# Reordering of the layer-0 start: modulation columns, normalised chunks and the first four input projections, with a new order of the three limb products

A Trainium2 kernel in Tile, reviewed for correctness before it was run.

## The reference

~~~python
import math
import jax, jax.numpy as jnp
from jax import lax
import numpy as np
D_MODEL = 1024
BATCH = 1
SEQ = 256
DEPTH = 2
GRID_W = 64
CTX_LEN = 256
N_FOURIER_GROUPS = 4
FOURIER_GROUP = 128
FOURIER_WIDTH = N_FOURIER_GROUPS * FOURIER_GROUP
N_Q_HEADS = 8
N_KV_HEADS = 2
HEAD_DIM = 64
GROUP = N_Q_HEADS // N_KV_HEADS
ATTN_WIDTH = N_Q_HEADS * HEAD_DIM
KV_WIDTH = N_KV_HEADS * HEAD_DIM
WINDOW = 128
BLOCK = 128
ROPE_BASE = 10000.0
OFF_Q = FOURIER_WIDTH
OFF_K = OFF_Q + ATTN_WIDTH
OFF_V = OFF_K + KV_WIDTH
OFF_G = OFF_V + KV_WIDTH
IN_WIDTH = OFF_G + 2 * D_MODEL
D_FF_DENSE = 2816
N_EXPERTS = 8
TOP_K = 2
D_FF_EXPERT = 3584
N_DENSE = (DEPTH + 1) // 2
N_MOE = DEPTH // 2
N_MOD = 6
EPS = 1e-6
NEG = -1e30
kernel_name = "hybrid_fourier_swa_moe_dit"
def rmsnorm(x, g):
    xf = x.astype(jnp.float32)
    r = lax.rsqrt(jnp.mean(xf * xf, axis=-1, keepdims=True) + EPS)
    return (xf * r).astype(x.dtype) * g
def adaln(cvec, w_mod, b_mod, n_chunks):
    m = jax.nn.silu(cvec) @ w_mod[:, :n_chunks * D_MODEL] + b_mod[:n_chunks * D_MODEL]
    return jnp.split(m, n_chunks, axis=-1)
def modulate(h, shift, scale):
    return h * (1.0 + scale) + shift
def axial_rope_tables(n_rows):
    rows = jnp.broadcast_to(jnp.arange(n_rows)[:, None], (n_rows, GRID_W)).reshape(-1).astype(jnp.float32)
    cols = jnp.broadcast_to(jnp.arange(GRID_W)[None, :], (n_rows, GRID_W)).reshape(-1).astype(jnp.float32)
    n_freq = HEAD_DIM // 4
    inv = ROPE_BASE ** (-jnp.arange(n_freq, dtype=jnp.float32) / n_freq)
    ar = rows[:, None] * inv
    ac = cols[:, None] * inv
    return jnp.cos(ar), jnp.sin(ar), jnp.cos(ac), jnp.sin(ac)
def rope_rotate(x, cos, sin):
    h = x.shape[-1] // 2
    x1, x2 = x[..., :h], x[..., h:]
    c = cos[None, :, None, :].astype(x.dtype)
    s = sin[None, :, None, :].astype(x.dtype)
    return jnp.concatenate([x1 * c - x2 * s, x1 * s + x2 * c], axis=-1)
def axial_rope(x, tabs):
    cr, sr, cc, sc = tabs
    a = HEAD_DIM // 2
    return jnp.concatenate([rope_rotate(x[..., :a], cr, sr), rope_rotate(x[..., a:], cc, sc)], axis=-1)
def fourier_mix(u):
    b, t, _ = u.shape
    ug = u.astype(jnp.float32).reshape(b, t, N_FOURIER_GROUPS, FOURIER_GROUP)
    f = jnp.fft.fft2(ug, axes=(1, 3), norm="ortho").real
    return f.reshape(b, t, FOURIER_WIDTH).astype(u.dtype)
def sink_logits(sink, lead_shape, q_len):
    s = sink.astype(jnp.float32).reshape(N_KV_HEADS, GROUP)[:, :, None, None]
    return jnp.broadcast_to(s, lead_shape + (N_KV_HEADS, GROUP, q_len, 1))
def latent_attention(q, k, v, kc, vc, sink):
    b, t = q.shape[:2]
    nb = t // BLOCK
    scale = HEAD_DIM ** -0.5
    qb = q.reshape(b, nb, BLOCK, N_KV_HEADS, GROUP, HEAD_DIM)
    def band(a):
        ap = jnp.pad(a, ((0, 0), (BLOCK, BLOCK), (0, 0), (0, 0)))
        return jnp.concatenate(
            [ap[:, j * BLOCK:j * BLOCK + t].reshape(b, nb, BLOCK, N_KV_HEADS, HEAD_DIM) for j in range(3)],
            axis=2)
    kb, vb = band(k), band(v)
    s_loc = jnp.einsum('bnqhgd,bnkhd->bnhgqk', qb, kb).astype(jnp.float32) * scale
    qpos = jnp.arange(BLOCK)
    kpos = jnp.arange(3 * BLOCK) - BLOCK
    kabs = (jnp.arange(nb) * BLOCK)[:, None] + kpos[None, :]
    in_win = jnp.abs(kpos[None, :] - qpos[:, None]) <= WINDOW
    valid = in_win[None] & ((kabs >= 0) & (kabs < t))[:, None, :]
    s_loc = jnp.where(valid[None, :, None, None], s_loc, NEG)
    s_ctx = jnp.einsum('bnqhgd,bchd->bnhgqc', qb, kc).astype(jnp.float32) * scale
    s = jnp.concatenate([s_loc, s_ctx, sink_logits(sink, (b, nb), BLOCK)], axis=-1)
    p = jax.nn.softmax(s, axis=-1).astype(v.dtype)
    n_loc = 3 * BLOCK
    n_ctx = kc.shape[1]
    o = (jnp.einsum('bnhgqk,bnkhd->bnqhgd', p[..., :n_loc], vb)
         + jnp.einsum('bnhgqc,bchd->bnqhgd', p[..., n_loc:n_loc + n_ctx], vc))
    return o.reshape(b, t, ATTN_WIDTH)
def context_attention(qc, kc, vc, sink):
    b, c = qc.shape[:2]
    scale = HEAD_DIM ** -0.5
    q = qc.reshape(b, c, N_KV_HEADS, GROUP, HEAD_DIM)
    s = jnp.einsum('bqhgd,bkhd->bhgqk', q, kc).astype(jnp.float32) * scale
    s = jnp.concatenate([s, sink_logits(sink, (b,), c)], axis=-1)
    p = jax.nn.softmax(s, axis=-1).astype(vc.dtype)
    o = jnp.einsum('bhgqk,bkhd->bqhgd', p[..., :c], vc)
    return o.reshape(b, c, ATTN_WIDTH)
def split_heads(a, n_heads):
    return a.reshape(a.shape[:-1] + (n_heads, HEAD_DIM))
def merge_branches(u, o_attn, g_f, g_a, w_f, w_a, w_o):
    y = jax.nn.sigmoid(g_f) * (fourier_mix(u) @ w_f) + jax.nn.sigmoid(g_a) * (o_attn @ w_a)
    return y @ w_o
def swiglu(h, w_g, w_u, w_d):
    return (jax.nn.silu(h @ w_g) * (h @ w_u)) @ w_d
def moe_swiglu(h, w_router, w_g, w_u, w_d):
    shp = h.shape
    t = h.reshape(-1, shp[-1])
    logits = (t @ w_router).astype(jnp.float32)
    topv, topi = lax.top_k(logits, TOP_K)
    wts = jax.nn.softmax(topv, axis=-1)
    combine = jnp.sum(wts[..., None] * jax.nn.one_hot(topi, N_EXPERTS, dtype=jnp.float32), axis=1).astype(h.dtype)
    y = jnp.zeros_like(t)
    for e in range(N_EXPERTS):
        y = y + combine[:, e:e + 1] * swiglu(t, w_g[e], w_u[e], w_d[e])
    return y.reshape(shp)
def setup_inputs(seed: int = 0) -> dict:
    key = jax.random.key(seed)
    ks = jax.random.split(key, 21)
    f32 = jnp.float32
    nrm = lambda k, shp, s: jax.random.normal(k, shp, f32) * s
    D = D_MODEL
    return {
        "x": nrm(ks[0], (BATCH, SEQ, D), 1.0),
        "c": nrm(ks[1], (BATCH, D), 1.0),
        "ctx": nrm(ks[2], (BATCH, CTX_LEN, D), 1.0),
        "c_ctx": nrm(ks[3], (D,), 1.0),
        "w_mod": nrm(ks[4], (DEPTH, D, N_MOD * D), 0.5 * D ** -0.5),
        "b_mod": nrm(ks[5], (DEPTH, N_MOD * D), 0.02),
        "norm1_g": 1.0 + nrm(ks[6], (DEPTH, D), 0.02),
        "norm2_g": 1.0 + nrm(ks[7], (DEPTH, D), 0.02),
        "w_in": nrm(ks[8], (DEPTH, D, IN_WIDTH), D ** -0.5),
        "sink": nrm(ks[9], (DEPTH, N_Q_HEADS), 0.5),
        "w_fourier": nrm(ks[10], (DEPTH, FOURIER_WIDTH, D), FOURIER_WIDTH ** -0.5),
        "w_attn": nrm(ks[11], (DEPTH, ATTN_WIDTH, D), ATTN_WIDTH ** -0.5),
        "w_out": nrm(ks[12], (DEPTH, D, D), D ** -0.5),
        "w_gate_d": nrm(ks[13], (N_DENSE, D, D_FF_DENSE), D ** -0.5),
        "w_up_d": nrm(ks[14], (N_DENSE, D, D_FF_DENSE), D ** -0.5),
        "w_down_d": nrm(ks[15], (N_DENSE, D_FF_DENSE, D), D_FF_DENSE ** -0.5),
        "w_router": nrm(ks[16], (N_MOE, D, N_EXPERTS), D ** -0.5),
        "w_gate_e": nrm(ks[17], (N_MOE, N_EXPERTS, D, D_FF_EXPERT), D ** -0.5),
        "w_up_e": nrm(ks[18], (N_MOE, N_EXPERTS, D, D_FF_EXPERT), D ** -0.5),
        "w_down_e": nrm(ks[19], (N_MOE, N_EXPERTS, D_FF_EXPERT, D), D_FF_EXPERT ** -0.5),
        "final_g": 1.0 + nrm(ks[20], (D,), 0.02),
    }
def reference(x, c, ctx, c_ctx, w_mod, b_mod, norm1_g, norm2_g, w_in, sink, w_fourier, w_attn, w_out,
              w_gate_d, w_up_d, w_down_d, w_router, w_gate_e, w_up_e, w_down_e, final_g):
    xl, xc = x, ctx
    b, t = xl.shape[:2]
    n_rows = t // GRID_W
    tabs = axial_rope_tables(n_rows)
    c_lat = c[:, None, :]
    c_cx = c_ctx[None, None, :]
    for l in range(DEPTH):
        last = l == DEPTH - 1
        sh1, sc1, ga1, sh2, sc2, ga2 = adaln(c_lat, w_mod[l], b_mod[l], N_MOD)
        hl = modulate(rmsnorm(xl, norm1_g[l]), sh1, sc1)
        pl = hl @ w_in[l]
        q = axial_rope(split_heads(pl[..., OFF_Q:OFF_K], N_Q_HEADS), tabs)
        k = axial_rope(split_heads(pl[..., OFF_K:OFF_V], N_KV_HEADS), tabs)
        v = split_heads(pl[..., OFF_V:OFF_G], N_KV_HEADS)
        if last:
            csh1, csc1 = adaln(c_cx, w_mod[l], b_mod[l], 2)
            hc = modulate(rmsnorm(xc, norm1_g[l]), csh1, csc1)
            pkv = hc @ w_in[l][:, OFF_K:OFF_G]
            kc = split_heads(pkv[..., :KV_WIDTH], N_KV_HEADS)
            vc = split_heads(pkv[..., KV_WIDTH:], N_KV_HEADS)
        else:
            csh1, csc1, cga1, csh2, csc2, cga2 = adaln(c_cx, w_mod[l], b_mod[l], N_MOD)
            hc = modulate(rmsnorm(xc, norm1_g[l]), csh1, csc1)
            pc = hc @ w_in[l]
            qc = split_heads(pc[..., OFF_Q:OFF_K], N_Q_HEADS)
            kc = split_heads(pc[..., OFF_K:OFF_V], N_KV_HEADS)
            vc = split_heads(pc[..., OFF_V:OFF_G], N_KV_HEADS)
            oc = context_attention(qc, kc, vc, sink[l])
            yc = merge_branches(pc[..., :OFF_Q], oc, pc[..., OFF_G:OFF_G + D_MODEL], pc[..., OFF_G + D_MODEL:],
                                w_fourier[l], w_attn[l], w_out[l])
        ol = latent_attention(q, k, v, kc, vc, sink[l])
        yl = merge_branches(pl[..., :OFF_Q], ol, pl[..., OFF_G:OFF_G + D_MODEL], pl[..., OFF_G + D_MODEL:],
                            w_fourier[l], w_attn[l], w_out[l])
        xl = xl + ga1 * yl
        hl2 = modulate(rmsnorm(xl, norm2_g[l]), sh2, sc2)
        if l % 2 == 0:
            i = l // 2
            ffn = lambda h: swiglu(h, w_gate_d[i], w_up_d[i], w_down_d[i])
        else:
            i = l // 2
            ffn = lambda h: moe_swiglu(h, w_router[i], w_gate_e[i], w_up_e[i], w_down_e[i])
        xl = xl + ga2 * ffn(hl2)
        if not last:
            xc = xc + cga1 * yc
            hc2 = modulate(rmsnorm(xc, norm2_g[l]), csh2, csc2)
            xc = xc + cga2 * ffn(hc2)
    return rmsnorm(xl, final_g)
_drawn_inputs = setup_inputs
def setup_inputs(seed=0):
    import zlib
    import numpy as np
    out = dict(_drawn_inputs(seed))
    spreads = {}
    factors = {'ctx': 2.942, 'norm1_g': 5.73, 'norm2_g': 4.626, 'sink': 8.0, 'final_g': 2.944}
    for name, (base, spread) in spreads.items():
        noise = np.random.default_rng([zlib.crc32(name.encode()), seed]).standard_normal(out[name].shape)
        drawn = base * np.exp(spread * noise) if base else spread * noise
        out[name] = __import__('jax').numpy.asarray(drawn.astype(out[name].dtype))
    for name, factor in factors.items():
        out[name] = (out[name] * factor).astype(out[name].dtype)
    return out
~~~

## The kernel before

This version passed the check below.

Parts that the change does not touch are left out, as marked.

~~~python
import itertools
from contextlib import ExitStack, nullcontext
import numpy as np
import concourse.bass as bass
import concourse.tile as tile
from concourse import mybir
from concourse._compat import with_exitstack
from concourse.masks import make_identity
F32 = mybir.dt.float32
F32R = mybir.dt.float32r
I32 = mybir.dt.int32
AF = mybir.ActivationFunctionType
OP = mybir.AluOpType
AX = mybir.AxisListType
PSUM = bass.MemoryType.PSUM
D = 1024
KC = D // 128
TL = 256
TC = 256
T2 = TL + TC
GRID_W = 64
NG = 4
NH = 8
NKV = 2
HD = 64
OFF_Q = 512
OFF_K = 1024
OFF_V = 1152
OFF_G = 1280
IN_W = 3328
FF_D = 2816
NE = 8
FF_E = 3584
NMOD = 6
EPS = 1e-6
NEG = -1e30
ROPE_BASE = 10000.0
# ... lines 38 to 54 left out
PACE = ({"attn": 0.75, "mod": 0.3}, {"attn": 0.36, "mod": 0.65})
LAG = (9, 20)
NT_ = 3
NTAB = 2 * 256 + 256 + 1024
FEW = 64
# ... lines 60 to 62 left out
def hybrid_kernel(ctx, tc, x, c, ctx_in, c_ctx, w_mod, b_mod, norm1_g, norm2_g, w_in, sink, w_fourier,
# ... lines 64 to 66 left out
    V, A, P_, G, S = nc.vector, nc.scalar, nc.tensor, nc.gpsimd, nc.sync
# ... lines 68 to 71 left out
    const = ctx.enter_context(tc.tile_pool(name="const", bufs=1))
    rawp = ctx.enter_context(tc.tile_pool(name="raw", bufs=2))
    rA = ctx.enter_context(tc.tile_pool(name="rA", bufs=4))
    hlp = ctx.enter_context(tc.tile_pool(name="hl", bufs=3))
# ... lines 76 to 104 left out
    class Stream:
# ... lines 106 to 118 left out
        def load(self):
# ... lines 120 to 123 left out
            t = pool.tile([128, 8, 256], F32, name="raw", tag=tag)
# ... lines 125 to 130 left out
        def split(self):
# ... lines 132 to 137 left out
            if k == 0:
                self.highs = self.hlp.tile([128, 2, 8, 128], F32R, name="wh", tag="wh", bufs=3)
# ... lines 140 to 143 left out
        def low(self):
# ... lines 145 to 148 left out
            if k == 0:
                self.lows = self.hlp.tile([128, 2, 8, 128], F32R, name="wl", tag="wl", bufs=2)
# ... lines 151 to 157 left out
        def ahead(self):
            self.low()
            while self.split_n < min(self.next + self.look, len(self.halves)):
                self.split()
        def take(self):
            while self.split_n <= self.next:
                self.split()
# ... lines 165 to 169 left out
    def wcols(w, off_rows, n, c0, width):
        return ap_of(w, off_rows * width + c0, [[width, 128], [128 * width, n], [1, 256]])
    def mm3(stream, ps, wh, wl, ks, acts, start=True, stop=True):
        n = len(ks)
        for i, k in enumerate(ks):
# ... lines 175 to 180 left out
    cvec = const.tile([128, KC, 2], F32, name="cvec")
    cld = const.tile([128, 2, KC], F32, name="cld")
    S.dma_start(cld[:, 0, :], ap_of(c, 0, [[KC, 128], [1, KC]]))
    S.dma_start(cld[:, 1, :], ap_of(c_ctx, 0, [[KC, 128], [1, KC]]))
    ident = const.tile([128, 128], F32, name="ident")
    make_identity(nc, ident)
    ones = const.tile([128, 128], F32, name="ones")
    G.memset(ones, 1.0)
    one_col = const.tile([128, 15], F32, name="one_col")
    G.memset(one_col, 0.0)
    G.memset(one_col[:, 7:8], 1.0)
    one_row = const.tile([128, 15], F32R, name="one_row")
    V.tensor_copy(one_row, one_col)
    mhalf = const.tile([128, 4], F32, name="mhalf")
    G.memset(mhalf, -0.5)
    A.activation(cvec.rearrange("p k v -> p v k"), cld, AF.Silu)
    xT = const.tile([128, KC, T2], F32, name="xT")
    mod = [const.tile([128, 48, 2], F32, name=f"mod{l}") for l in range(2)]
    cols = const.tile([128, 128], F32, name="cols")
    A1 = const.tile([128, KC, 2], F32, name="A1")
    A2 = const.tile([128, KC, 2], F32, name="A2")
    ga = const.tile([128, KC, 2], F32, name="ga")
    sink_b = const.tile([128, 16], F32, name="sink_b")
    v4 = const.tile([128, 4], F32, name="v4")
    rstd = const.tile([128, 4], F32, name="rstd")
    ss4 = const.tile([128, 4], F32, name="ss4")
    ssq = const.tile([128, 2, 2], F32, name="ssq")
# ... lines 208 to 210 left out
    def adaln_units(ps_pool, todo, raw_at, nraw, acc_at, nacc, queue, rows=None, may=None, high=None):
        total, first, nv0 = sum(t[2] for t in todo), todo[0], todo[0][2]
        gathered = [0, None]
        def finish(l, u, nv, acc):
            if rows:
                while may and not may():
                    yield
                if gathered[1] is None:
                    gathered[1] = ps_pool.tile([8, 512], F32, name="psr", tag="s", bufs=2)
# ... lines 220 to 234 left out
                if gathered[0] == total:
# ... lines 236 to 239 left out
                    pt = ps_pool.tile([128, 4, nu, nv], F32, name="psm", tag="t", bufs=NT_)
# ... lines 241 to 252 left out
            ps = ps_pool.tile([128, 4, 2], F32, name="psm", tag="t", bufs=NT_)
# ... lines 254 to 313 left out
    def stats(ssum, v, ps_pool):
        ps = ps_pool.tile([128, 2], F32, name="pst", tag="t", bufs=NT_)
# ... lines 316 to 319 left out
    class Norm:
        def __init__(self, scale, shift, ring, dg, ps_pool, limbs=None, keep=None, tb=NT_):
# ... lines 322 to 324 left out
            self.psb = ps_pool.tile([128, 512], F32, name="psb", tag="t", bufs=tb)
# ... lines 326 to 347 left out
        def chunk(self, ch, v):
# ... lines 349 to 354 left out
            if self.keep is not None:
                A.activation(self.keep[:, ch, :], t, AF.Identity, bias=self.shift[:, ch, v:v + 1])
                return
            hh, hl = self.limbs
            A.activation(hh[:, ch, sl], t, AF.Identity, bias=self.shift[:, ch, v:v + 1],
                         scale=self.scale[:, ch, v:v + 1])
            V.tensor_tensor(hl[:, ch, sl], t2, hh[:, ch, sl].bitcast(F32), op=OP.subtract)
    def two(n, nk, acts):
        w = [stream.take(), stream.take()]
        ps = [psA.tile([128, 512], F32, name="psp", tag="mm", bufs=3) for _ in range(2)]
        for k in range(nk):
            ah, al = acts(k)
            for p, (wh, wl) in zip(ps, w):
                P_.matmul(p[:, :n], wh[:, k, :], ah, start=(k == 0), stop=False)
                P_.matmul(p[:, :n], wh[:, k, :], al, start=False, stop=False)
                P_.matmul(p[:, :n], wl[:, k, :], ah, start=False, stop=(k == nk - 1))
                tick()
            if k == nk // 2:
# ... lines 373 to 375 left out
    def tail(nk, acts, done_with, hooks):
        w = [stream.take() for _ in range(3)]
        ps = [psA.tile([128, 512], F32, name="psp", tag="mm", bufs=3) for _ in range(3)]
        n = 0
        for v in range(2):
            sl = slice(v * 256, (v + 1) * 256)
            for i, (wh, wl) in enumerate(w):
                for k in range(nk):
                    ah, al = acts(k)
                    P_.matmul(ps[i][:, sl], wh[:, k, :], ah[:, sl], start=(k == 0), stop=False)
                    P_.matmul(ps[i][:, sl], wh[:, k, :], al[:, sl], start=False, stop=False)
                    P_.matmul(ps[i][:, sl], wl[:, k, :], ah[:, sl], start=False, stop=(k == nk - 1))
                    for f in hooks.get((v, i, k), ()):
                        f()
# ... lines 390 to 393 left out
    def pair(stream, psA, hh, hl, norm=None, hooks={}):
        w = [stream.take(), stream.take()]
        ps = [psA.tile([128, 512], F32, name="psp", tag="mm", bufs=3) for _ in range(2)]
        for v in range(2) if norm else (None,):
            sl = slice(v * 256, (v + 1) * 256) if norm else slice(0, T2)
            for k in range(KC):
# ... lines 400 to 403 left out
                if k >= 6 and v != 0 and stream.split_n < len(stream.halves):
                    stream.split()
                for p, (wh, wl) in zip(ps, w):
                    P_.matmul(p[:, sl], wh[:, k, :], hh[:, k, sl], start=(k == 0), stop=False)
                    P_.matmul(p[:, sl], wl[:, k, :], hh[:, k, sl], start=False, stop=False)
                for p, (wh, wl) in zip(ps, w):
                    P_.matmul(p[:, sl], wh[:, k, :], hl[:, k, sl], start=False, stop=(k == KC - 1))
        stream.low()
        return ps
    def attention(l, nt, sb, ps_pool, QS, QS_at, KK, VV, o_out, prog, xp):
# ... lines 414 to 419 left out
        def scores(i):
# ... lines 421 to 427 left out
            ps = ps_pool.tile([128, 512], F32, name="pss", tag="s", bufs=2)
# ... lines 429 to 434 left out
            st = sb.tile([128, 8], F32, name="st", tag="st", bufs=6)
# ... lines 436 to 440 left out
        def exps(i):
# ... lines 442 to 444 left out
            p = sb.tile([128, 512], F32, name="p", tag="p", bufs=4)
# ... lines 446 to 455 left out
        def flip(i):
# ... lines 457 to 459 left out
            if a == 0:
                PT[j, t] = [xp.tile([128, 4, 2, 128], F32R, name=nm, tag=nm, bufs=2) for nm in ("xh", "xlo")]
            hi, lo = PT[j, t]
            pt = ps_pool.tile([128, 4, 128], F32, name="ptr", tag="t", bufs=NT_)
            p = Pt.pop(i)[0]
            for k in range(nk):
                P_.transpose(pt[:, k, :], p[:, k * 128:(k + 1) * 128], ident)
# ... lines 467 to 469 left out
        def values(j, t):
            k0, k1 = keys(t)
            nk = (k1 - k0) // 128
            hi, lo = PT.pop((j, t))
            po = ps_pool.tile([128, 256], F32, name="po", tag="t", bufs=NT_)
            for k in range(nk):
# ... lines 476 to 478 left out
            if t == 0:
                o32[j] = sb.tile([128, nt * 128], F32, name="o32", tag="o32", bufs=1)
            half = sb.tile([64, 256], F32, name="half", tag="rr", bufs=2)
# ... lines 482 to 486 left out
            if t == nt - 1:
                r = o32.pop(j)[:, :nt * 128]
                A.activation(o_out[:, 0, j, :], r, AF.Copy)
                V.tensor_tensor(o_out[:, 1, j, :], r, o_out[:, 0, j, :].bitcast(F32), op=OP.subtract)
        for i in range(3):
            while not ready(i):
                yield
            scores(i)
# ... lines 495 to 498 left out
        for i, (j, t, a) in enumerate(items):
            while not ready(i + 3):
                yield
            scores(i + 3)
            yield
            if rest:
                rest.pop()()
            exps(i + 3)
            if a == 0 and i > 2:
# ... lines 508 to 511 left out
            yield
        rest.pop()()
        values(*items[-3][:2])
        yield
        values(*items[-1][:2])
        yield
    def fourier_first(streams, sb, ps_pool, u, nab):
        r = []
        for s in range(streams):
            ps = ps_pool.tile([128, 2, 256], F32, name="psab", tag="mm", bufs=3)
# ... lines 522 to 524 left out
            ab = sb.tile([128, 2, 256], F32, name="ab", tag="ab", bufs=nab)
# ... lines 526 to 529 left out
    def fourier_second(abs_, g, ps_pool, f_out):
        for s, ab in enumerate(abs_):
            ps = ps_pool.tile([128, 512], F32, name="psf", tag="mm", bufs=3)[:, :256]
# ... lines 533 to 556 left out
    PARTS = ((0, 8), (8, 16), (16, 22))
# ... lines 558 to 567 left out
    tabp = A_st.enter_context(tc.tile_pool(name="tabp", bufs=1))
    four_c = tabp.tile([128, 256], F32, name="four_c")
    masks = tabp.tile([128, 2, 128], F32R, name="masks")
    ident_r = tabp.tile([128, 128], F32R, name="ident_r")
    tab = []
    def load_tab():
        tab.clear()
        for i, o_ in enumerate((0, 768, 1280)):
            tab.append(tabp.tile([128, 512], F32, name=f"tab{i}", tag="tab", bufs=3))
# ... lines 577 to 579 left out
    class Chunks:
        def __init__(self, nm, pool=rA, tag="half", n=T2):
            self.t = [pool.tile([128, 4, n], F32R, name=nm, tag=tag) for _ in range(2)]
        def __getitem__(self, at):
            p, ch, cols_ = at
            return self.t[ch // 4][p, ch % 4, cols_]
    hh0 = Chunks("hh")
    hl0 = Chunks("hl")
    psA_st = ExitStack()
    psA = psA_st.enter_context(tc.tile_pool(name="psA", bufs=2, space=PSUM))
    with ExitStack() as st:
        ld = st.enter_context(tc.tile_pool(name="ld", bufs=1))
        rows = ld.tile([128, 128], F32, name="rows")
        mraw, part, hx, xin, early, early_w = {}, {}, {}, {}, [], []
        big = lambda nm: ld.tile([128, 2048], F32, name=nm, tag="big", bufs=4)
        def mload(c):
            mraw[c] = big("mraw").rearrange("p (k n) -> p k n", k=8)
            for i in range(2):
# ... lines 598 to 603 left out
        tx = ld.tile([128, KC, T2], F32, name="tx")
        c4 = ld.tile([128, KC, 4], F32R, name="c4")
        A.activation(c4[:, :, 0:2], cvec, AF.Copy)
        V.tensor_tensor(c4[:, :, 2:4], cvec, c4[:, :, 0:2].bitcast(F32), op=OP.subtract)
        both = ld.tile([4, 2], F32, name="both")
        V.tensor_tensor(both, ident[0:4, 0:2], ident[0:4, 2:4], op=OP.add)
        def limbs(c, i, eng):
            h = ld.tile([128, 4, 256], F32R, name="mh", tag="mh", bufs=4)
            lo = ld.tile([128, 4, 256], F32R, name="ml", tag="ml", bufs=4)
            src = mraw[c][:, 4 * i:4 * i + 4, :]
            A.activation(h, src, AF.Copy)
            eng.tensor_tensor(lo, src, h.bitcast(F32), op=OP.subtract)
            part.setdefault(c, []).append((h, lo))
        def on_pe(c):
            ps = hx["g", c] = psA.tile([4, 256], F32, name="psg", tag="t", bufs=NT_)
# ... lines 619 to 621 left out
        def on_pe_raw(c):
            ps = hx["g", c] = psA.tile([4, 256], F32, name="psg", tag="t", bufs=NT_)
            for kc in range(8):
                P_.matmul(ps[0:2, :], cvec[:, kc, :], mraw[c][:, kc, :], start=(kc == 0), stop=(kc == 7))
        def columns(c, n=4):
            rw = ld.tile([4, 256], F32, name="rw", tag="rw", bufs=2)
            A.activation(rw[:n], hx.pop(("g", c))[:n], AF.Copy)
            pc = psA.tile([128, 2, 2], F32, name="psm", tag="t", bufs=NT_)
            for i in range(2):
# ... lines 631 to 633 left out
        def on_dve(c, k0=0, k1=8):
            if k0 == 0:
                part[c] = [ld.tile([128, 256], F32, name="acc", tag=f"acc{v}", bufs=1) for v in range(2)]
# ... lines 637 to 643 left out
        def dve_cols(c):
            pc = psA.tile([128, 2, 2], F32, name="psm", tag="t", bufs=NT_)
# ... lines 646 to 661 left out
        def x_in(s):
            for t in range(2):
                for q in range(2):
                    tag, bufs = (("s", 2), ("mm", 3))[q]
                    pt = psA.tile([128, 4, 128], F32, name="pt", tag=tag, bufs=bufs)
# ... lines 667 to 670 left out
        def over_tokens(v):
            if v == 0:
                hx["psb"] = psA.tile([128, 512], F32, name="psb", tag="mm", bufs=3)
            dg = ld.tile([128, 2, 128], F32, name="dg", tag="dg", bufs=2)
# ... lines 675 to 678 left out
        def scaled_x(c0, c1, eng):
            for c in range(c0, c1):
                if eng is G and "sbb" not in hx:
                    hx["sbb"] = ld.tile([128, 512], F32, name="sbb", tag="sbb", bufs=1)
                    A.activation(hx["sbb"], hx["psb"], AF.Copy)
                eng.tensor_tensor(tx[:, c, :], xT[:, c, :], hx.get("sbb", hx["psb"]), op=OP.mult)
        def normed(c, eng):
            t2 = ld.tile([128, 512], F32, name="t2", tag="t2", bufs=2)
            for v in range(2):
                vs = slice(v * 256, (v + 1) * 256)
                eng.tensor_scalar(t2[:, vs], tx[:, c, vs], A1[:, c, v:v + 1], mod[0][:, c, v:v + 1],
                                  op0=OP.mult, op1=OP.add)
                A.activation(hh0[:, c, vs], tx[:, c, vs], AF.Identity, bias=mod[0][:, c, v:v + 1],
                             scale=A1[:, c, v:v + 1])
            V.tensor_tensor(hl0[:, c, :], t2, hh0[:, c, :].bitcast(F32), op=OP.subtract)
        def take():
            early_w.append(stream.take())
            early.append(psA.tile([128, 512], F32, name="psp", tag="mm", bufs=3) if len(early) < 3 else
                         psA.tile([128, 512], F32, name="psq", tag="s", bufs=2))
        def prods(tiles, chunks):
            for i in tiles:
                wh, wl = early_w[i]
                for k in chunks:
                    P_.matmul(early[i], wh[:, k, :], hh0[:, k, :], start=(k == 0), stop=False)
                    P_.matmul(early[i], wl[:, k, :], hh0[:, k, :], start=False, stop=False)
                    P_.matmul(early[i], wh[:, k, :], hl0[:, k, :], start=False, stop=(k == KC - 1))
# ... lines 705 to 708 left out
        def gain_cols():
            pr = psA.tile([128, 128], F32, name="pr", tag="t", bufs=NT_)
            P_.transpose(pr, rows, ident)
            V.tensor_copy(cols, pr)
        def make_masks():
            V.tensor_copy(ident_r, ident)
            mk = ld.tile([128, 2, 128], F32, name="mk")
# ... lines 716 to 724 left out
        xload(1)
        mload(0)
        mload(1)
        stream.load()
        squares(0)
        x_in(0)
        squares(1)
        mload(2)
        x_in(1)
        mload(3)
        stream.load()
        gain_cols()
        on_pe_raw(0)
        mload(4)
        over_tokens(0)
        over_tokens(1)
        scaled_x(0, 1, V)
        columns(0, 2)
        on_pe_raw(1)
        mload(5)
        scaled_x(1, 3, G)
        normed(0, V)
        take()
        take()
        limbs(2, 0, V)
        limbs(2, 1, V)
        late = []
        for c in range(1, KC + 2):
            if c + 5 < KC:
                mload(c + 5)
            if 1 < c < KC:
                on_pe(c)
            if 0 <= c - 2 < KC:
                prods((0, 1), (c - 2,))
                late.append(c - 2)
            if c < KC:
                columns(c, 2 if c == 1 else 4)
            if c + 2 < KC:
                limbs(c + 2, 0, V)
            if 3 <= c + 1 < KC:
                scaled_x(c + 1, c + 2, G)
            if c < KC:
                normed(c, G)
            if c + 2 < KC:
                limbs(c + 2, 1, V)
            if 1 < c < KC:
                prods((2, 3), tuple(late[:2]))
                del late[:2]
            if c == 1:
                stream.eng = V
                take()
                take()
                stream.eng = V
# ... lines 778 to 783 left out
        while late:
            prods((2, 3), (late.pop(0),))
# ... lines 786 to 788 left out
    def mixer(l, limbs, r16, psk, psv, when_mixed=None, when_merging=None, pre=(), xp=None, room=None):
        n = T2 if l == 0 else TL
        hh, hl = limbs
        attn_st = ExitStack()
        def proj(nn):
            wh, wl = stream.take()
            ps = psA.tile([128, 512], F32, name="psp", tag="mm", bufs=3)
            mm3(stream, ps[:, :nn], wh, wl, range(8), [(hh[:, k, :nn], hl[:, k, :nn]) for k in range(8)])
            return ps
        pre = list(pre)
        lp = mixer_st[l].enter_context(tc.tile_pool(name=f"lp{l}", bufs=1))
        at = attn_st.enter_context(tc.tile_pool(name=f"attn{l}", bufs=1))
        KK = [[at.tile([128, T2], F32R, name=f"kk{kv}{i}") for i in range(2)] for kv in range(NKV)]
        VV = at.tile([128, 4, NKV, 128], F32R, name="VV")
        QS = {}
        def rotate(dst, ps, nn, scale):
            raw = at.tile([128, 256], F32, name="rraw", tag="rr", bufs=2)
            sh = at.tile([128, 256], F32, name="rsh", tag="rr", bufs=2)
# ... lines 807 to 813 left out
        def q_tile(j):
            ps = pre.pop(0) if pre else proj(n)
            q = lp.tile([128, 512], F32, name="q", tag=f"q{j % 2}", bufs=1)
            rotate(q, ps, n, 0.125)
            pending.append(lambda: q_limbs(j, q))
        def q_limbs(j, q):
            for a in range(2):
                QS_at[2 * j + a] = ticks[0] + LAG[l]
                s_ = QS[2 * j + a] = at.tile([128, n], F32R, name="qs", tag="qs", bufs=4)
# ... lines 823 to 825 left out
        def settle():
            while pending:
                pending.pop(0)()
        U, AB = {}, {}
        def u_tile(g):
            ps = u_ps.pop(0) if u_ps else proj(n)
            U[g] = lp.tile([128, 512], F32, name="U", tag="U", bufs=2)
            A.activation(U[g][:, :n], ps[:, :n], AF.Copy)
            settle()
        QS_at, pending = {}, []
        kt = lp.tile([128, T2], F32, name="kt", tag="q0", bufs=1)
        rotate(kt, psk, T2, 1.0)
        vt = lp.tile([128, T2], F32, name="vt", tag="q1", bufs=1)
# ... lines 839 to 851 left out
        pv = psA.tile([128, 4, NKV, 64], F32, name="pv", tag="t", bufs=NT_)
# ... lines 853 to 857 left out
        ft = r16.tile([128, 2, 4, n], F32R, name="ft", tag="ro")
        o = r16.tile([128, 2, 4, n], F32R, name="o", tag="ro")
# ... lines 860 to 862 left out
        def first(g):
            AB[g] = fourier_first(n // 256, lp, psA, U.pop(g), 2)
        def second(g):
            fourier_second(AB.pop(g), g, psA, ft)
        def late_q(j):
            while prog["scores"] < 2 * (j - 1) * (n // 128):
                ticks[0] += 1
                step("attn")
# ... lines 871 to 885 left out
        def gate(pool, tag, bufs, t=None):
            ps = proj(n)
            if t is None:
                t = pool.tile([128, 512], F32, name="th", tag=tag, bufs=bufs)
            A.activation(t[:, :n], ps[:, :n], AF.Tanh, scale=0.5)
            return t
        def halves(src):
            for k in range(2):
                wh, wl = stream.take()
                for i in range(2):
                    ps = psA.tile([128, 512], F32, name="psp", tag="mm", bufs=3)
                    mm3(stream, ps[:, :n], wh, wl, range(i * 4, i * 4 + 4),
                        [(src[:, 0, c_, :n], src[:, 1, c_, :n]) for c_ in range(4)])
                    yield 2 * i + k, ps
        yf = {}
        for p in range(2):
            for i, ps in halves(ft):
# ... lines 903 to 905 left out
                yf[f] = pool.tile([128, 512], F32, name="yf", tag=tag, bufs=bufs)
# ... lines 907 to 920 left out
        if l:
            tha = room.tile([128, 8, n], F32, name="tha", tag="raw2")
# ... lines 923 to 928 left out
        mg = mixer_st[l].enter_context(tc.tile_pool(name=f"mg{l}", bufs=1))
        rw_of.append(mg)
        yh, yl = (Chunks(nm, xp, nm, n) if l else mg.tile([128, KC, n], F32R, name=nm) for nm in ("xh", "xlo"))
        owed = []
        for p in range(2):
            th = early_th[4 * p:4 * p + 4] or [gate(mg, "th", 4) for _ in range(4)]
            for i, ps in halves(o):
# ... lines 936 to 938 left out
                if owed:
                    owed.pop()()
                V.tensor_tensor(y, y, yf[f][:, :n], op=OP.add)
                A.activation(yh[:, f, :], y, AF.Copy)
                owed.append(lambda f=f, y=y: V.tensor_tensor(yl[:, f, :], y, yh[:, f, :].bitcast(F32),
                                                             op=OP.subtract))
        owed.pop()()
        return yh, yl, mg, lp
    mixer_st = [ExitStack(), ExitStack()]
# ... lines 948 to 951 left out
    def products(n, nk, acts, ssum, q, first_f, last_f, square=True, after=None, last=None):
# ... lines 953 to 967 left out
        for f in range(f, last_f):
            wh, wl = stream.take()
            ps = psA.tile([128, 512], F32, name="psp", tag="mm", bufs=3)
            mm3(stream, ps[:, :n], wh, wl, range(nk), [acts(k) for k in range(nk)])
            done_with(f, ps)
    def tail_and_pair(nk, acts, ssum, q, scale, shift, ring, dg, hh, hl):
        norm = Norm(scale, shift, ring, dg, psA, limbs=(hh, hl))
        def done_with(f, ps, v):
            residual(f, ps, v)
# ... lines 977 to 986 left out
    with ExitStack() as st:
        r16 = st.enter_context(tc.tile_pool(name="r16", bufs=2))
        modp = st.enter_context(tc.tile_pool(name="modp", bufs=1, side="right"))
        mx_ = [modp.tile([128, 512], F32, name=f"mx{i}") for i in range(4)]
        bgq["mod"].append(adaln_units(psA, [(0, u, 2) for u in (4, 5)], lambda i: mx_[2 + i % 2], 2,
                                      lambda i: mx_[:2], 1, G))
        def more_mod():
            ring = r16.tile([128, 8, T2], F32, name="ring", tag="ro")
            bgq["mod"].append(adaln_units(psA, [(0, u, 2) for u in range(6, 10)], lambda i: ring[:, i % 8, :], 8,
                                          lambda i: (mx_[:2], mx_[2:])[i % 2], 2, S,
                                          lambda: rw_of[0].tile([8, 512], F32, name="rw", tag="rw"),
                                          lambda: rw_of))
        yh, yl, mg, lp = mixer(0, (hh0, hl0), r16, early[0], early[1], more_mod, pre=early[2:])
        need(0, 5)
        gate_cols(0, 2, 0.5, 2)
        ssum = mg.tile([128, T2], F32, name="ssum", tag="y1", bufs=1)
        sq = lambda n: mg.tile([128, n], F32, name="sq", tag="th", bufs=4)
# ... lines 1004 to 1009 left out
        wide = lambda pool, tag, bufs: pool.tile([128, 2, 256], F32, name="nt", tag=tag, bufs=bufs)
        ring = [wide(lp, tag, 2) for tag in ("U", "U", "ab", "ab")]
        dg = lp.tile([128, 4, 128], F32, name="dg", tag="q0", bufs=1)
# ... lines 1013 to 1016 left out
        modp2 = st.enter_context(tc.tile_pool(name="modp2", bufs=1, side="right"))
        pace["mod"] = 0.55
        for todo in ([(0, u, 2) for u in range(10, 12)], [(1, u, 2) for u in range(4)],
                     [(1, u, 1) for u in range(4, 12)]):
            bgq["mod"].append(adaln_units(
                psA, todo, lambda i: modp2.tile([128, 512], F32, name="rawm", tag="rawm", bufs=8), 8,
                lambda i: [modp2.tile([128, 512], F32, name="acc", tag="acc", bufs=4) for _ in range(2)], 2, S,
                lambda: modp2.tile([8, 512], F32, name="rw", tag="rw"),
                high=lambda: [modp2.tile([128, 512], F32R, name="limb", tag="limb", bufs=3) for _ in range(2)]))
        ff = st.enter_context(tc.tile_pool(name="ff", bufs=1))
        ssum = ff.tile([128, 512], F32, name="ssum", tag="ssum")
        sq = lambda n: ff.tile([128, n], F32, name="sq", tag="sq", bufs=2)
        for a, b in PARTS:
            ah = r16.tile([128, 8, T2], F32R, name="ah", tag="ro")
            al = r16.tile([128, 8, T2], F32R, name="al", tag="ro")
            for j in range(a, b, 2):
                sg = []
                for br in range(2):
                    for k in range(2):
                        if j == 0 and br == 0:
                            ps = first[k]
                        else:
                            wh, wl = stream.take()
                            ps = psA.tile([128, 512], F32, name="psp", tag="mm", bufs=3)
                            mm3(stream, ps, wh, wl, range(8), [(hh[:, i, :], hl[:, i, :]) for i in range(8)])
                        if br == 0:
                            t = ff.tile([128, 512], F32, name="sg", tag="sg", bufs=3)
                            A.activation(t, ps, AF.Silu)
                            sg.append(t)
                        else:
                            i = j - a + k
                            t = ff.tile([128, 512], F32, name="af", tag="af", bufs=2)
# ... lines 1049 to 1062 left out
        dg = ff.tile([128, 4, 128], F32, name="dg", tag="af", bufs=2)
        psk, psv = tail_and_pair(b - a, a_at, ssum, sq, A1, mod[1][:, 0:8, :], ring, dg, hh, hl)
        dump("x2", xT)
    rawx = ctx.enter_context(tc.tile_pool(name="rawx", bufs=2, side="right"))
# ... lines 1067 to 1069 left out
    class Whole:
        def __init__(self, pool, tag, **kw):
            self.t = pool.tile([128, 2048], F32, name="raw", tag=tag, **kw)
# ... lines 1073 to 1077 left out
    class Pair:
        def __init__(self, pool, tags):
            self.t = [pool.tile([128, 1024], F32, name="raw", tag=tag) for tag in tags]
# ... lines 1081 to 1108 left out
    BL = ((0, 1024), (1024, 1024), (2048, 1024), (3072, 512))
    NB = len(BL)
    BLOCKS = [(e, b) for e in range(NE) for b in range(NB)]
# ... lines 1112 to 1137 left out
    class Flow:
# ... lines 1139 to 1157 left out
        def high(self):
            if not self.todo:
# ... lines 1160 to 1162 left out
                self.hi[i] = hlp.tile([128, 2048], F32R, name="eh", tag="wh", bufs=3)
# ... lines 1164 to 1179 left out
        def low(self):
# ... lines 1181 to 1183 left out
            if i not in self.lo:
                pool, tag, n = ((hlp, "wl", 2), (hlp, "wl", 2), (raw2, "raw2", 1))[i % 3]
                self.lo[i] = pool.tile([128, 2048], F32R, name="el", tag=tag, bufs=n)
# ... lines 1187 to 1197 left out
        def upto(self, highs, lows):
            highs, lows = min(highs, len(self.us)), min(lows, len(self.us))
            while self.n_low < lows or self.n_high < highs:
                if self.n_low < lows and self.owed:
                    self.low()
                else:
                    self.high()
        def take(self, look=2):
            i = self.next
            self.upto(i + 1, i + 1)
# ... lines 1208 to 1211 left out
    wr = const.tile([128, KC, NE], F32, name="wr")
    S.dma_start(wr, ap_of(w_router, 0, [[NE, 128], [128 * NE, KC], [1, NE]]))
    before = rawx.tile([128, NE, NE], F32, name="before", bufs=1)
    G.affine_select(out=before, in_=ones[:, 0:64].rearrange("p (a b) -> p a b", a=NE),
                    pattern=[[1, NE], [-1, NE]], base=0, channel_multiplier=0, compare_op=OP.is_gt, fill=0.0)
    rt1 = lambda shape, nm: rawx.tile(shape, F32, name=nm, bufs=1)
# ... lines 1218 to 1221 left out
    d0, dl0 = (rawx.tile([128, 2, 128], F32R, name=nm, bufs=1) for nm in ("d0", "dl0"))
    xl = xT[:, :, 256:512].rearrange("p c (t i) -> p c t i", t=2)
    upto = rawx.tile([128, 128], F32, name="upto", bufs=1)
    G.affine_select(out=upto, in_=ones, pattern=[[1, 128]], base=0, channel_multiplier=-1,
                    compare_op=OP.is_gt, fill=0.0)
    back = const.tile([128, 128], F32R, name="back")
# ... lines 1228 to 1235 left out
    def gather(es, base, info):
        d, dl, w = d0, dl0, 128 * len(es)
        if es[0] > 1 or base:
            d, dl = (ex.tile([128, 2, 256], F32R, name=nm, tag=tag, bufs=1) for nm, tag in
# ... lines 1240 to 1246 left out
        for e in es:
            if e % 3 == 2:
                x3 = raw3.tile([128, 2, KC, 128], F32R, name="x3", tag="raw3")
                info[e].update(x=[x3[:, 0], x3[:, 1]])
            else:
                info[e].update(x=[xp.tile([128, KC, 128], F32R, name=nm, tag=nm) for nm in ("xh", "xlo")])
        nk = 512 // w
        of = ([(th, d)] + ([] if base else [(tl, dl)]), [(tl, d)])
        for ch in range(0, KC, nk):
            for l in range(2):
                p = psB.tile([128, nk, w], F32, name="pg", tag="t", bufs=2)
# ... lines 1258 to 1276 left out
        for i, e in enumerate(es):
            di = dl[:, :, i * 128:i * 128 + 128].bitcast(F32)
            p = psB.tile([128, 512], F32, name="pd", tag="t", bufs=2)
# ... lines 1280 to 1283 left out
            dT = ex.tile([128, 256], F32R, name="dT", tag="dT", bufs=3)
            cs = mp.tile([128, 1], F32, name="cs", tag="cs", bufs=3)
# ... lines 1286 to 1289 left out
    with ExitStack() as st:
        r16 = ctx.enter_context(tc.tile_pool(name="r8", bufs=2, side="right"))
        srow, hrow = [], []
        def rows_of_norm(lp):
# ... lines 1294 to 1299 left out
            both = r16.tile([128, 4, 4, 128], F32, name="both", tag="ro")
            srow.extend(both[:, i] for i in (0, 1))
            hrow.extend(both[:, i] for i in (2, 3))
            pb = psA.tile([128, NE], F32, name="pb", tag="t", bufs=NT_)
# ... lines 1304 to 1313 left out
        def diagonals(col, q, lp, tag):
            dg = lp.tile([128, 4, 128], F32, name="dg", tag=tag, bufs=1)
# ... lines 1316 to 1318 left out
        def row(dst, dg):
            p = psA.tile([128, 4, 128], F32, name="prow", tag="t", bufs=NT_)
            P_.matmul(p, ones, dg, start=True, stop=True)
            A.activation(dst, p, AF.Copy)
        xp = ctx.enter_context(tc.tile_pool(name="xp", bufs=2, side="right"))
        raw2 = ctx.enter_context(tc.tile_pool(name="raw2", bufs=1, side="right"))
# ... lines 1325 to 1327 left out
        mp = ctx.enter_context(tc.tile_pool(name="mp", bufs=1, side="right"))
        raw3 = ctx.enter_context(tc.tile_pool(name="raw3", bufs=1, side="right"))
# ... lines 1330 to 1333 left out
        th = mp.tile([128, 2, D], F32R, name="th")
        tl = mp.tile([128, 2, D], F32R, name="tl")
        sel, comb, rank, sel_few = (mp.tile([128, 2, NE], F32, name=nm) for nm in
                                    ("sel", "comb", "rank", "sel_few"))
        posl = rank
        most = mp.tile([128, 1], I32, name="most")
        counts = mp.tile([128, NE], I32, name="counts")
        cnt = mp.tile([128, 1], F32, name="cnt")
        at_of = mp.tile([128, 3, NE], F32, name="at_of")
        pos = at_of[:, 0:2, :]
        few = mp.tile([128, NE], F32, name="few")
        gate_cols(1, 2, 0.5, 1)
        xa = [[lp.tile([128, 4, 128], F32, name="xa", tag="U" if q else "ab", bufs=2) for q in range(2)]
              for t in range(2)]
        pl = [psA.tile([128, NE], F32, name="pl", tag="s", bufs=2) for _ in range(2)]
# ... lines 1349 to 1353 left out
        def by_tokens(f):
            for t in range(2):
                if f % 4 == 0:
                    px[t] = psA.tile([128, 4, 128], F32, name="px", tag="t", bufs=NT_)
# ... lines 1358 to 1378 left out
        ssum = mg.tile([128, TL], F32, name="ssum", tag="y1", bufs=1)
        last_sq = []
        products(TL, 8, lambda k: (yh[:, k, :], yl[:, k, :]), ssum,
                 lambda n: mg.tile([128, n], F32, name="sq", tag="sq", bufs=2), 0, 8, after=after, last=last_sq)
        flow.add(until(unit_at[2], lambda: Pair(xp, ("xh", "xlo"))))
        pst = psA.tile([128, 2], F32, name="pst", tag="t", bufs=NT_)
# ... lines 1385 to 1406 left out
        pp = psA.tile([128, 3, NE], F32, name="pp", tag="t", bufs=NT_)
# ... lines 1408 to 1414 left out
        def load_count(e):
            tokens[e] = nc.values_load(counts[0:1, e:e + 1], min_val=0, max_val=TL,
                                       skip_runtime_bounds_check_because="a count of TL tokens",
                                       engines=[getattr(mybir.EngineType, x) for x in ("PE", "DVE", "Activation")])
        def normed(q):
            for t in range(2):
                x_ = xa[t][q].rearrange("p k i -> p (k i)")
# ... lines 1422 to 1439 left out
        psB = ctx.enter_context(tc.tile_pool(name="psB", bufs=2, space=PSUM))
# ... lines 1441 to 1456 left out
    with ExitStack() as st:
        ex = st.enter_context(tc.tile_pool(name="ex", bufs=2))
# ... lines 1459 to 1462 left out
        flow.free.append(until(unit_at[NB], lambda: Four(
            [ex.tile([128, 4, 128], F32, name="raw", tag=tag, bufs=n)
             for tag, n in (("yt", 2), ("yt", 2), ("ych", 1), ("ycl", 1))])))
        flow.load()
        def weights():
            mx = mp.tile([128, 2], F32, name="mx")
# ... lines 1469 to 1477 left out
        def rows_of_gates():
            dg = []
            for q in range(2):
                dg.append(ex.tile([128, 4, 128], F32, name="dgx", tag="yt"))
# ... lines 1482 to 1484 left out
            for q in range(2):
                p = psB.tile([128, 4, 128], F32, name="pgb", tag="t")
# ... lines 1487 to 1489 left out
        def row_of_final_gain():
            rows = []
            for q in range(2):
                r = ex.tile([128, 4, 128], F32, name="fgr", tag="yt")
# ... lines 1494 to 1497 left out
            for q in range(2):
                p = psB.tile([128, 4, 128], F32, name="pfg", tag="t", bufs=2)
# ... lines 1500 to 1502 left out
        def scatter(py, info):
            yt = []
            for q in range(2):
                yt.append(ex.tile([128, 4, 128], F32, name="yt", tag="yt"))
# ... lines 1507 to 1509 left out
            for q in range(2):
                yh = ex.tile([128, 4, 128], F32R, name="ych", tag="ych", bufs=1)
                yl = ex.tile([128, 4, 128], F32R, name="ycl", tag="ycl", bufs=1)
# ... lines 1513 to 1516 left out
                for t in range(2):
                    p = psB.tile([128, 4, 128], F32, name="psc", tag="t", bufs=2)
# ... lines 1519 to 1523 left out
        def scale_last(q, py, info):
            yt = last[q] = ex.tile([128, 4, 128], F32, name="ytl", tag="yt")
            V.scalar_tensor_tensor(yt, py[q].rearrange("p (k i) -> p k i", k=4), info["cs"],
                                   ga2b[:, 4 * q:4 * q + 4, :], op0=OP.mult, op1=OP.mult)
        def finish(info):
            xg = {}
            def to_tokens(t, q):
                xs = xl[:, 4 * q:4 * q + 4, t, :]
                p = psB.tile([128, 4, 128], F32, name="psc", tag="t", bufs=2)
                P_.matmul(p, info["dT"][:, t * 128:(t + 1) * 128].bitcast(F32), last[q], start=True, stop=True)
                V.tensor_tensor(xs, xs, p, op=OP.add)
                sq = ex.tile([128, 4, 128], F32, name="sq", tag="sg", bufs=1)
# ... lines 1536 to 1539 left out
            def gain(t):
                xg[t] = ex.tile([128, 4, 128], F32, name="xg", tag=("eah", "sg")[t], bufs=1)
                V.tensor_tensor(xg[t], xl[:, 0:4, t, :], fgb[:, 0:4, :], op=OP.mult)
            def write(t):
                fo = ex.tile([128, 4, 128], F32, name="fo", tag=("eal", "yt")[t], bufs=1 + t)
# ... lines 1545 to 1560 left out
        def experts(base, flow):
# ... lines 1562 to 1616 left out
            def fold(ps, wd, e, when):
                eb = []
                def copy():
                    eb.append(ex.tile([128, 1024], F32R, name="eb", tag="eb", bufs=1))
# ... lines 1621 to 1633 left out
            for j in range(end + 1):
                if j < end:
# ... lines 1636 to 1649 left out
                    pg = psB.tile([128, 1024], F32, name="pgt", tag="g", bufs=1)
                    pu = psB.tile([128, 1024], F32, name="pup", tag="u", bufs=1)
                    sg = []
                    for br, ps in enumerate((pg, pu)):
# ... lines 1654 to 1667 left out
                        def silu(ps=ps, wd=wd):
                            sg.append(ex.tile([128, 1024], F32, name="sg", tag="sg", bufs=1))
# ... lines 1670 to 1677 left out
                if j > 0:
# ... lines 1679 to 1681 left out
                    if b == 0:
                        py = [psB.tile([128, 512], F32, name=f"py{q}", tag=f"y{q}", bufs=1) for q in range(2)]
# ... lines 1684 to 1707 left out
        def transpose_act(a, aT, j, base, at):
# ... lines 1709 to 1711 left out
            ah, al = (ex.tile([128, n, 128], F32R, name=tag, tag=tag, bufs=1) for tag in tags)
            for k0 in range(0, n, 4):
                p = psB.tile([128, 4, 128], F32, name="pat", tag="t", bufs=2)
# ... lines 1715 to 1734 left out
_INS = ['x', 'c', 'ctx', 'c_ctx', 'w_mod', 'b_mod', 'norm1_g', 'norm2_g', 'w_in', 'sink', 'w_fourier',
        'w_attn', 'w_out', 'w_gate_d', 'w_up_d', 'w_down_d', 'w_router', 'w_gate_e', 'w_up_e', 'w_down_e',
        'final_g']
def kernel(**inputs):
# ... lines 1739 to 1742 left out
    for name in _INS + ["tabs"]:
        a = shape_tables() if name == "tabs" else np.ascontiguousarray(inputs[name])
        arrays[f"in_{name}"] = a
        args.append(nc.dram_tensor(f"in_{name}", a.shape, mybir.dt.from_np(a.dtype), kind="ExternalInput").ap())
    args.append(nc.dram_tensor("out_0", (1, TL, D), F32, kind="ExternalOutput").ap())
# ... lines 1748 to 1752 left out
~~~

## The change

The opening phase streams `w_mod` in eight chunks, turns each into shift and scale columns, normalises the matching chunk of `x`, and accumulates four early projections as chunks become ready. The change peels chunk 1 out of the loop, so that its columns, its normalisation and the first product on tiles 0 and 1 start sooner. Inside the loop, tiles 0 and 1 follow one chunk behind and tiles 2 and 3 three chunks behind, which gives TensorE independent work between `on_pe(c)` and `columns(c, 4)`. `prods` now issues both `wh` products next to each other, so consecutive matmuls share their stationary operand.

~~~diff
--- before.py
+++ after.py
@@ -699,10 +699,10 @@
             for i in tiles:
                 wh, wl = early_w[i]
                 for k in chunks:
                     P_.matmul(early[i], wh[:, k, :], hh0[:, k, :], start=(k == 0), stop=False)
-                    P_.matmul(early[i], wl[:, k, :], hh0[:, k, :], start=False, stop=False)
-                    P_.matmul(early[i], wh[:, k, :], hl0[:, k, :], start=False, stop=(k == KC - 1))
+                    P_.matmul(early[i], wh[:, k, :], hl0[:, k, :], start=False, stop=False)
+                    P_.matmul(early[i], wl[:, k, :], hh0[:, k, :], start=False, stop=(k == KC - 1))
         def small():
             S.dma_start(rows[0:96, :], ap_of(b_mod, 0, [[128, 96], [1, 128]]))
             S.dma_start(rows[96:112, :], ap_of(norm1_g, 0, [[128, 16], [1, 128]]))
             S.dma_start(rows[112:128, :], ap_of(norm2_g, 0, [[128, 16], [1, 128]]))
@@ -745,45 +745,42 @@
         scaled_x(1, 3, G)
         normed(0, V)
         take()
         take()
+        columns(1, 2)
         limbs(2, 0, V)
+        prods((0, 1), (0,))
+        normed(1, G)
         limbs(2, 1, V)
-        late = []
-        for c in range(1, KC + 2):
+        mload(6)
+        limbs(3, 0, V)
+        limbs(3, 1, V)
+        take()
+        take()
+        for c in range(2, KC):
             if c + 5 < KC:
                 mload(c + 5)
-            if 1 < c < KC:
-                on_pe(c)
-            if 0 <= c - 2 < KC:
-                prods((0, 1), (c - 2,))
-                late.append(c - 2)
-            if c < KC:
-                columns(c, 2 if c == 1 else 4)
+            on_pe(c)
+            if c > 2:
+                prods((2, 3), (c - 3,))
+            columns(c, 4)
             if c + 2 < KC:
                 limbs(c + 2, 0, V)
-            if 3 <= c + 1 < KC:
+            if c + 1 < KC:
                 scaled_x(c + 1, c + 2, G)
-            if c < KC:
-                normed(c, G)
+            normed(c, G)
             if c + 2 < KC:
                 limbs(c + 2, 1, V)
-            if 1 < c < KC:
-                prods((2, 3), tuple(late[:2]))
-                del late[:2]
-            if c == 1:
-                stream.eng = V
-                take()
-                take()
-                stream.eng = V
+            prods((0, 1), (c - 1,))
             if c == 6:
                 make_masks()
             if c == 3:
                 load_tab()
                 S.dma_start(four_c, ap_of(tabs, 512, [[NTAB, 128], [1, 256]]))
                 S.dma_start(sink_b, ap_of(sink, 0, [[0, 128], [1, 16]]))
-        while late:
-            prods((2, 3), (late.pop(0),))
+        prods((2, 3), (KC - 3, KC - 2))
+        prods((0, 1), (KC - 1,))
+        prods((2, 3), (KC - 1,))
         stream.split()
         stream.split()
     dump("xT", xT)
     def mixer(l, limbs, r16, psk, psv, when_mixed=None, when_merging=None, pre=(), xp=None, room=None):
~~~

## The check

The check is the build for the chip, then a run in the instruction-level simulator with its race detector on. The run must end, and the outputs must be finite and agree with the reference within bounds. The ways it can end:

A. it passes
B. a data race: two accesses to the same memory (SBUF, PSUM or DRAM) that nothing orders, a PSUM bank conflict among them
C. a semaphore race: a wait that different increments can meet, or an increment or clear that is not ordered with a wait and can change what the wait sees
D. deadlock or hang: instructions wait on each other for ever, whether the build finds the cycle, the simulator stops, or the run times out
E. NaN or inf turns up in an output or on the way
F. wrong values: finite, but they differ from the reference by more than the check allows
G. a read of memory that was never written or still holds another tile's data, or an access out of bounds
H. the build refuses the kernel: no space, an operand or instruction that the hardware rules do not allow, or a check of the builder such as low-precision accumulation
I. the chip stops the program with an error

## The review, before the run

**Coverage of the accumulation (highest risk).** Each of the four `early` tiles must see chunks 0 to 7 once, with 0 first and 7 last.
- Tiles 0 and 1 get chunk 0 before the loop. `prods((0, 1), (c - 1,))` for c = 2..7 gives 1..6, and the epilogue gives 7.
- Tiles 2 and 3 get `c - 3` for c = 3..7, which is 0..4. The epilogue gives `(KC - 3, KC - 2)` = 5, 6, and then 7.

Nothing is missing or doubled.

**Start and stop flags.** `start=(k == 0)` stays on the `wh`·`hh0` product, the first matmul into each bank. `stop` moves to `wl`·`hh0`, which is now last. Each tile is 512 fp32 columns, a full 2 KiB bank, so no other group's start can clear its written bits.

**Producers before consumers.**
- `columns(1, 2)` pops `("g", 1)`, which `on_pe_raw(1)` set earlier. Two rows is right, because that path writes `ps[0:2]`.
- `normed(1, G)` follows `columns(1, 2)` and `scaled_x(1, 3, G)`.
- `scaled_x` in the loop covers 3..7 for c = 2..6, each before its own `normed`.
- `prods((0, 1), (0,))` follows `normed(0, V)` and two `take()` calls.
- Tiles 2 and 3 are first used at c = 3, after the third and fourth `take()`.
- The final chunk 7 products follow `normed(7, G)`.

**PSUM slots.** Tag `mm` has three slots, holding `psb`, `early[0]` and `early[1]`. `early[2]` needs the slot of `psb`. Its last readers are `scaled_x(0, 1, V)` and the ScalarE copy into `sbb` made by `scaled_x(1, 3, G)`; both precede the first write at c = 3. `early[3]` takes an `s` slot left by `x_in`. Tag `t` has three slots and carries one `psg` and one `psm` per chunk; each is drained by `columns` before the next chunk, and `prods` takes nothing from it. `s`, `mm` and `t` still total eight banks.

**SBUF slots.**
- `big` has four slots. `mload(6)` needs the chunk 2 slot and comes after both `limbs(2, ...)`. `mload(7)` needs chunk 3 and comes at c = 2, after both `limbs(3, ...)`.
- `mh` and `ml` have four slots each. The prologue fills all four with chunks 2 and 3. `limbs(4, 0, V)` needs the first back, and `on_pe(2)` has read it by then. The same holds through chunk 7.
- `wh` has three slots and `wl` two. Four takes use two tiles of each, and the two final `stream.split()` calls use the third `wh`. This order is unchanged.
- `t2` and `rw` are short-lived double buffers.

In program order, every slot reused here has its last reader earlier, so there is no slot cycle. Tile derives the semaphores from the same accesses, and no raw synchronisation is touched.

**Dropped state.** `stream.eng = V` is gone, and the initial `eng` is outside the shown lines. The old code's first two takes already ran on that engine, so it is a legal one. If it is GpSimd, the low limbs become slower; the values and their ordering stand. `late` has no remaining use.

**Side work.** `load_tab()` at c = 3 and `make_masks()` at c = 6 remain inside range 2..7. No tile shape changes, so space is unchanged.

**Numerics.** The same three products are summed in another order, a change at fp32 rounding level. The only amplifier is the top-2 expert choice in layer 1, where a near tie would be needed to flip a token.

**Least trust:** the removed `stream.eng = V`, because its default is not visible, and then the reordered sum ahead of the router.

A 94%, B 1%, C 0.5%, D 1.5%, E 0.3%, F 1.5%, G 0.5%, H 0.5%, I 0.2%.

Forecast: A.

## The result

The version passed the check. It also gave the right result on a Trainium2 chip.

## Which parts matter

Each of these was run through the same check:

- the change without its part at lines 703 to 704 (from `P_.matmul(early[i], wl[:, k, :], hh0[:, k, :], start=False, stop=False`) of the kernel before: passed the check

## Why

**What the runs decide.** The whole change passed, and on a Trainium2 chip it gave the right result. The change without its part at lines 703 to 704 also passed, so the new schedule stands with the old limb order as well. The check accepts both orders of the three products under the new schedule. The new limb order under the old schedule was not run.

**Coverage of the four accumulators.** Tiles 0 and 1 get chunk 0 from `prods((0, 1), (0,))`, chunks 1 to 6 from `prods((0, 1), (c - 1,))` over c = 2..7, and chunk 7 after the loop. Tiles 2 and 3 get chunks 0 to 4 from `prods((2, 3), (c - 3,))` over c = 3..7, then `(KC - 3, KC - 2)` = 5 and 6, then 7. Each tile sees every chunk once, in ascending order. Leaving `KC - 3` out of the epilogue would have dropped chunk 5 from two projections and given finite wrong values (not run).

**The guard `if c > 2:`.** Without it, trip c = 2 would ask for chunk -1. `return self.t[ch // 4][p, ch % 4, cols_]` maps -1 to the last tile at index 3, which is chunk 7, and nothing has written chunk 7 by then.

**Flags.** The only `start=(k == 0)` stays on the first product of chunk 0. Each `early` tile is `[128, 512]` in F32, a whole 2 KiB bank, so no other tile's start can clear its written bits. The Trainium skill (PSUM — Partial Sum Buffer) says `last_mm` has no observable effect on hardware, so moving `stop` to the `wl` product cannot change the sum there. A start on a second product of chunk 0 would have discarded the first (not run).

**The peeled chunk 1.** `on_pe_raw(1)` writes `ps[0:2]`. Later in the code `columns(1, 2)` copies two rows, and `normed(1, G)` follows both it and `scaled_x(1, 3, G)`. Calling `columns(1)` with its default of four rows would have copied rows that this path never wrote (not run).

**Slots.**
- `psb`, `early[0]` and `early[1]` fill the three `mm` slots. The last reads of `psb` are `scaled_x(0, 1, V)` and the copy into `sbb`, made inside `scaled_x(1, 3, G)`. The first write of `early[2]` comes later in code, in trip c = 3.
- After `mload(5)`, the four `big` slots hold chunks 2 to 5. `mload(6)` stands after both `limbs(2, ...)` calls, and `mload(7)`, in trip c = 2, after both `limbs(3, ...)` calls.
- The four `mh` and four `ml` slots hold chunks 2 and 3 when the loop starts. `limbs(4, 0, V)` comes after `on_pe(2)` in the same trip, and each later chunk repeats this.

At each of these reuses the last reader precedes the new writer in code. Tile derives the waits from the tile accesses; the change adds no wait or increment by hand.

**What is not settled.** No run isolates the removal of `stream.eng = V`. The passing runs show that the default engine works, not which engine it is. Whether the new order is faster is not shown. The check's numbers are not printed either, so the margin before the top-2 choice in layer 1 is unknown.

## On a chip

A simulator pass leaves open the real timing of the reordered engines and the rounding of the new summation order ahead of the router. The reported Trainium2 run gave the right result, so neither spoiled the result in that run; the run measures neither. The harmlessness of the moved `stop` rests on the PSUM page cited above; for other inputs nothing is shown.

## The review in hindsight

The forecast of A was right. The deciding step was the trip-by-trip count of chunks for each pair of tiles, followed by the check that each reused slot has "its last reader earlier". The flag argument, one start per whole-bank tile, closed the limb reorder, and the run without that part agrees that both orders are accepted.

The argument about the dropped `stream.eng = V` was sound: the earlier code's first two takes already ran on the default engine. It looked mainly at the takes, though. The old assignment was never undone in the printed lines, so its removal may also reach the two closing `stream.split()` calls and later uses of the stream. The pass covers this, but the review did not say it.

The review did not work out what the guard `if c > 2:` protects against. `Chunks` by itself maps -1 to chunk 7.

## What to carry to other kernels

When a software-pipelined loop is peeled or its lags change, write out the list of indices that each consumer gets from prologue, loop and epilogue, and check that every index appears once with the starting one first. Look at what an index below zero would resolve to at the loop's first trip. When products within an accumulation group are swapped, check that the group's only start stays on its first matmul and that no other start reaches its bank and quadrants while the sum is open; the skill's PSUM page says the last flag has no observable effect on trn2. For each rotating tag, place the last reader of the old tile before the first writer of the new one in code order.
